# A change to a kernel

A Trainium2 kernel in Tile for eight cores. Each change is traced through the code before it is run; then its result is given, and at the end why.

## The inputs

From the reference program:

~~~python
D_MODEL = 1024
BATCH = 1
SEQ = 1024
DEPTH = 2
N_A_LAYERS = DEPTH // 2
N_B_LAYERS = DEPTH - N_A_LAYERS
A_HEADS = 8
A_HEAD_DIM = 64
A_INNER = A_HEADS * 2 * A_HEAD_DIM
B_HEADS = 16
B_KV_HEADS = 2
B_HEAD_DIM = 64
B_GROUP = B_HEADS // B_KV_HEADS
B_INNER = B_HEADS * B_HEAD_DIM
WINDOW = 128
Q_BLOCK = 128
EPS = 1e-6
ADA_STD = 0.02
kernel_name = "yoco_diffattn_swa_sink_hybrid"
_drawn_inputs = setup_float32
def setup_float32(seed: int = 0) -> dict:
    key = jax.random.key(0)
    ks = iter(jax.random.split(key, 32))
    nrm = lambda shape, std: std * jax.random.normal(next(ks), shape, dtype=jnp.float32)
    gain = lambda shape: 1.0 + nrm(shape, 0.02)
    d = D_MODEL
    kv_width = 2 * B_KV_HEADS * B_HEAD_DIM
    return {
        "x": nrm((BATCH, SEQ, d), 1.0),
        "c": nrm((BATCH, d), 1.0),
        "a_norm_g": gain((N_A_LAYERS, d)),
        "a_ada_w": nrm((N_A_LAYERS, d, 3 * d), ADA_STD),
        "a_ada_b": nrm((N_A_LAYERS, 3 * d), 0.02),
        "a_w_in": nrm((N_A_LAYERS, d, 4 * A_INNER), d ** -0.5),
        "a_q_norm_g": gain((N_A_LAYERS, A_HEAD_DIM)),
        "a_k_norm_g": gain((N_A_LAYERS, A_HEAD_DIM)),
        "a_lambda_q1": nrm((N_A_LAYERS, A_HEAD_DIM), 0.1),
        "a_lambda_k1": nrm((N_A_LAYERS, A_HEAD_DIM), 0.1),
        "a_lambda_q2": nrm((N_A_LAYERS, A_HEAD_DIM), 0.1),
        "a_lambda_k2": nrm((N_A_LAYERS, A_HEAD_DIM), 0.1),
        "a_subln_g": gain((N_A_LAYERS, 2 * A_HEAD_DIM)),
        "a_w_out": nrm((N_A_LAYERS, A_INNER, d), A_INNER ** -0.5),
        "kv_norm_g": gain((d,)),
        "kv_ada_w": nrm((d, 2 * d), ADA_STD),
        "kv_ada_b": nrm((2 * d,), 0.02),
        "w_kv": nrm((d, kv_width), d ** -0.5),
        "kv_k_norm_g": gain((B_HEAD_DIM,)),
        "b_norm_g": gain((N_B_LAYERS, d)),
        "b_ada_w": nrm((N_B_LAYERS, d, 3 * d), ADA_STD),
        "b_ada_b": nrm((N_B_LAYERS, 3 * d), 0.02),
        "b_w_in": nrm((N_B_LAYERS, d, 2 * B_INNER), d ** -0.5),
        "b_q_norm_g": gain((N_B_LAYERS, B_HEAD_DIM)),
        "b_sinks": nrm((N_B_LAYERS, B_HEADS), 0.5),
        "b_w_out": nrm((N_B_LAYERS, B_INNER, d), B_INNER ** -0.5),
    }
def setup_float32(seed=0):
    import zlib
    import numpy as np
    out = dict(_drawn_inputs(seed))
    spreads = {}
    factors = {'a_norm_g': 8.0,
     'a_ada_b': 3.403,
     'a_q_norm_g': 8.0,
     'a_k_norm_g': 8.0,
     'a_lambda_q1': 4.281,
     'a_lambda_k1': 8.0,
     'a_lambda_q2': 8.0,
     'a_subln_g': 8.0,
     'kv_norm_g': 8.0,
     'kv_ada_b': 8.0,
     'kv_k_norm_g': 8.0,
     'b_norm_g': 8.0,
     'b_ada_b': 7.593,
     'b_q_norm_g': 8.0,
     'b_sinks': 6.439}
    for name, (base, spread) in spreads.items():
        noise = np.random.default_rng([zlib.crc32(name.encode()), seed]).standard_normal(out[name].shape)
        drawn = base * np.exp(spread * noise) if base else spread * noise
        out[name] = __import__('jax').numpy.asarray(drawn.astype(out[name].dtype))
    for name, factor in factors.items():
        out[name] = (out[name] * factor).astype(out[name].dtype)
    return out
def setup_inputs():
    return {k: jnp.asarray(v).astype(jnp.bfloat16) for k, v in setup_float32(0).items()}
~~~

## The kernel

This version passes the check below. Parts that the changes do not touch are left out, as marked.

~~~python
from concourse import bass, mybir
from concourse.kernels.custom_comms.mesh import (
# ... lines 3 to 8 stand in the diff
ALU = mybir.AluOpType
ACT = mybir.ActivationFunctionType
AX = mybir.AxisListType
RG = [list(range(8))]
EPS = 1e-6
ALL = ("core_a", "core_b", "hbm")
# ... lines 15 to 23 left out
def kernel(tc, ins, outs):
    nc = tc.nc
    out = outs[0]
    pid = nc.partition_id()
    from contextlib import ExitStack
    es = ExitStack()
    with es:
        const = es.enter_context(tc.sbuf_pool(name="const", bufs=1))
        wts = es.enter_context(tc.sbuf_pool(name="wts", bufs=1))
        ps_cm = tc.psum_pool(name="psa", bufs=1)
        ps = ps_cm.__enter__()
        early_cm = tc.sbuf_pool(name="early", bufs=1)
        early = early_cm.__enter__()
# ... lines 37 to 43 stand in the diff
            return nc.sync.dma_start(
                out=w_in[:, :, j * 128:(j + 1) * 128],
                in_=ins["a_w_in"][0, :, bass.ds(pid * 128 + j * 1024, 128)].rearrange("(k p) c -> p k c", p=128),
            )
        front = tc.manual_schedule(engines={E.SP, E.PE, E.DVE, E.Activation, E.Pool})
        front.__enter__()
        x_sb = {}
        def ld_x(t):
            x_sb[t] = early.tile([128, 1024], BF, name="x_sb", bufs=5)
            return nc.sync.dma_start(out=x_sb[t][:], in_=ins["x"][0, t * 128:(t + 1) * 128, :])
        nc.scalar.dma_start(out=crow[:], in_=ins["c"][0, :].rearrange("(a p) -> a p", p=128))
        for k0 in (0, 4):
            nc.sync.dma_start(out=wada_a[:, k0:k0 + 4, :],
                              in_=ins["a_ada_w"][0, k0 * 128:k0 * 128 + 512, :].rearrange("(k p) c -> p k c", p=128))
        nc.sync.dma_start(out=x_own[:], in_=ins["x"][0, bass.ds(pid * 128, 128), :])
# ... lines 59 to 61 left out
        vrow = early.tile([12, 128], BF, name="vrow")
        vrow2 = early.tile([21, 128], BF, name="vrow2")
        srow = early.tile([1, 656], BF, name="srow")
        def load_vectors(dst, parts):
            for lo, hi, src in parts:
                nc.gpsimd.dma_start(out=dst[lo:hi, :], in_=src.rearrange("(a p) -> a p", p=128))
        def load_small():
            o = 0
            for nm, n in (("a_q_norm_g", 64), ("a_k_norm_g", 64), ("a_lambda_q1", 64), ("a_lambda_q2", 64),
                          ("a_lambda_k1", 64), ("a_lambda_k2", 64), ("a_subln_g", 128),
                          ("kv_k_norm_g", 64), ("b_q_norm_g", 64), ("b_sinks", 16)):
                src = ins[nm]
                src = src[:].unsqueeze(0) if len(src.shape) == 1 else src[0:1, :]
                nc.gpsimd.dma_start(out=srow[0:1, o:o + n], in_=src)
                o += n
        def late_loads(after):
            def ld(out, in_):
                d = nc.sync.dma_start(out=out, in_=in_)
                tc.add_manual_dep(d.ins, after.ins.name, sync_dep, reason="pace loads behind the first exchange")
            wada_b = early.tile([128, 8, 640], BF, name="wada_b", tag="wada")
            w_oa = wts.tile([128, 8, 1024], BF, name="w_oa")
            w_kv = wts.tile([128, 8, 256], BF, name="w_kv")
            w_bi = wts.tile([128, 8, 2048], BF, name="w_bi")
            for d in [ld_win(2), ld_win(3)] + [ld_x(t) for t in range(1, 8)]:
                tc.add_manual_dep(d.ins, after.ins.name, sync_dep, reason="pace loads behind the first exchange")
            ld(wada_b[:, :, 0:256], ins["kv_ada_w"][:, :].rearrange("(k p) c -> p k c", p=128))
            ld(wada_b[:, :, 256:640], ins["b_ada_w"][0].rearrange("(k p) c -> p k c", p=128))
            ld(w_oa[:], ins["a_w_out"][0].rearrange("(k p) c -> p k c", p=128))
            ld(w_kv[:], ins["w_kv"][:, :].rearrange("(k p) c -> p k c", p=128))
            for j in range(2):
                ld(w_bi[:, :, j * 1024:(j + 1) * 1024],
                   ins["b_w_in"][0, :, j * 1024:(j + 1) * 1024].rearrange("(k p) c -> p k c", p=128))
            return wada_b, w_oa, w_kv, w_bi
        idf = const.tile([128, 128], F32, name="idf")
        nc.gpsimd.memset(idf[:], 1.0)
        nc.gpsimd.affine_select(out=idf[:], in_=idf[:], pattern=[[1, 128]], base=0, channel_multiplier=-1,
                                compare_op=ALU.is_equal, fill=0.0)
        load_vectors(vrow, ((8, 11, ins["a_ada_b"][0, :]), (0, 8, ins["a_norm_g"][0, :])))
        nh = const.tile([128, 128], F32, name="nh")
        nc.vector.memset(nh[:], -0.5)
        dm = early.tile([128, 512], BF, name="dm")
        nc.vector.memset(dm[:], 0.0)
        idb = const.tile([128, 128], BF, name="idb")
        nc.vector.tensor_copy(out=idb[:], in_=idf[:])
        idh = const.tile([128, 128], F16, name="idh")
        nc.vector.tensor_copy(out=idh[:], in_=idf[:])
        ones_b = const.tile([128, 128], BF, name="ones_b")
        nc.vector.memset(ones_b[:], 1.0)
        ones_f = const.tile([2, 128], F32, name="ones_f")
        nc.vector.memset(ones_f[:], 1.0)
        ones_h = const.tile([128, 128], F16, name="ones_h")
        nc.vector.memset(ones_h[:], 1.0)
        def warm(n):
            wm = ps.tile([128, 1024], F32, name="wm", tag="s", bufs=2)
            for _ in range(n):
                nc.tensor.matmul(wm[:, 0:512], lhsT=idb[:], rhs=dm[:], start=True, stop=True)
        def rsq(dst, ss, n, width, eps=EPS):
            tmp = const.tile([128, width], F32, name="rsq_tmp", tag=f"rsq{width}", bufs=2)
            nc.gpsimd.tensor_scalar(out=tmp[:], in0=ss, scalar1=1.0 / n, scalar2=eps, op0=ALU.mult, op1=ALU.add)
            return nc.gpsimd.tensor_tensor(out=dst, in0=tmp[:], in1=nh[:, 0:width], op=ALU.pow)
        vps = ps.tile([128, 8], BF, name="vps", tag="tr", bufs=3)
# ... lines 123 to 126 left out
        nc.scalar.activation(out=cth[:], in_=cv[:], func=ACT.Tanh, scale=0.5)
        sc = const.tile([128, 8], F32, name="sc")
        nc.vector.scalar_tensor_tensor(out=sc[:], in0=cth[:], scalar=1.0, in1=cv[:], op0=ALU.add, op1=ALU.mult)
        nc.vector.tensor_scalar(out=sc[:], in0=sc[:], scalar1=0.5, scalar2=None, op0=ALU.mult)
        schl = const.tile([128, 8, 2], F16, name="schl")
        nc.vector.tensor_copy(out=schl[:, :, 0], in_=sc[:])
        nc.vector.tensor_tensor(out=schl[:, :, 1], in0=sc[:], in1=schl[:, :, 0], op=ALU.subtract)
        epst = const.tile([128, 1], F32, name="epst")
        nc.vector.memset(epst[:], EPS)
# ... lines 136 to 138 left out
        nc.vector.memset(tbl[:, 8:9], -1.0e30)
        nc.vector.memset(tbl[:, 9:16], 0.0)
        slope = const.tile([128, 1], F32, name="slope")
        flag = const.tile([128, 1], F32, name="flag")
        nc.vector.tensor_copy(out=slope[:], in_=tbl[:, bass.ds(pid, 1)])
        nc.vector.tensor_copy(out=flag[:], in_=tbl[:, bass.ds(pid + 8, 1)])
        junk = early.tile([128, 1024], BF, name="junk")
        ssx = const.tile([128, 1], F32, name="ssx")
        nc.scalar.activation(out=junk[:], in_=x_own[:], func=ACT.Square, accum_out=ssx[:])
        def columns(rows, n, name):
            vp = ps.tile([128, n], BF, name="vp", tag="tr", bufs=3)
            nc.tensor.transpose(vp[:], rows[0:n, :], idb[0:n, 0:n])
            v = const.tile([128, n], F32, name=name)
# ... lines 152 to 157 stand in the diff
                for k in range(8):
                    nc.tensor.matmul(pt[:, v, :], lhsT=w[:, k, v * 128:(v + 1) * 128], rhs=schl[:, k, :],
                                     start=(k == 0), stop=(k == 7))
            mine = const.tile([128, nv + extra], F32, name=f"mine_{name}")
            nc.vector.tensor_reduce(out=mine[:, 0:nv], in_=pt[:], axis=AX.X, op=ALU.add)
            last = nc.vector.tensor_tensor(out=mine[:, 0:nv], in0=mine[:, 0:nv], in1=bias, op=ALU.add)
            ev = const.tile([128, 8, nv + extra], F32, name=f"every_{name}")
            return mine, ev, last
        mA, evA, mA_i = ada(wada_a, 3, vec[:, 8:11], "a", 1)
        mA_i = rsq(mA[:, 3:4], ssx[:], 1024.0, 1)
# ... lines 168 to 173 stand in the diff
        nc.gpsimd.iota(biasA[:], pattern=[[1, 1024]], base=-896, channel_multiplier=-1,
                       allow_small_or_imprecise_dtypes=True)
        nc.gpsimd.affine_select(out=biasA[:], in_=biasA[:], pattern=[[-1, 1024]], base=896, channel_multiplier=1,
                                compare_op=ALU.is_ge, fill=-1.0e30)
        warm(6)
        adaA = const.tile([128, 24], F32, name="adaA")
        nc.vector.tensor_copy(out=adaA[:].rearrange("p (r f) -> p r f", r=8), in_=evA[:, :, 0:3])
        gs = const.tile([128, 8], F32, name="gs")
        nc.vector.scalar_tensor_tensor(out=gs[:], in0=adaA[:, 8:16], scalar=1.0, in1=vec[:, 0:8],
                                       op0=ALU.add, op1=ALU.mult)
        shl = const.tile([128, 8, 2], F16, name="shl")
        nc.vector.tensor_copy(out=shl[:, :, 0], in_=adaA[:, 0:8])
        nc.vector.tensor_tensor(out=shl[:, :, 1], in0=adaA[:, 0:8], in1=shl[:, :, 0], op=ALU.subtract)
        whi = wts.tile([128, 8, 512], F16, name="whi")
        wlo = wts.tile([128, 8, 256], F16, name="wlo")
        sW = const.tile([128, 512], F32, name="sW")
        srw = const.tile([2, 512], F32, name="srw")
        def shift_mm(c):
            sps = ps.tile([2, 256], F32, name="sps", tag="tr", bufs=3)
            for k in range(8):
                nc.tensor.matmul(sps[:], lhsT=shl[:, k, :], rhs=w_in[:, k, c], start=(k == 0), stop=(k == 7))
            return sps
        def shift_bc(c):
            sbp = ps.tile([128, 256], F32, name="sbp", tag="tr", bufs=3)
            nc.tensor.matmul(sbp[:], lhsT=ones_f[:], rhs=srw[:, c], start=True, stop=True)
            nc.scalar.copy(out=sW[:, c], in_=sbp[:])
        work_cm = tc.sbuf_pool(name="worka", bufs=1)
        work = work_cm.__enter__()
        xT = const.tile([128, 8, 1024], BF, name="xT")
        qkT = work.tile([128, 4, 1024], F16, name="qkT")
        vz = work.tile([128, 8, 256], F16, name="vz")
        z_sb = work.tile([128, 8, 128], F32, name="z_sb")
        oT = const.tile([128, 8, 128], F16, name="oT")
        def turn(t):
            turn_copy(t, turn_mm(t))
        def turn_mm(t):
            tp = ps.tile([128, 8, 128], BF, name="xtp", tag="tr", bufs=3)
            for k in range(8):
                nc.tensor.transpose(tp[:, k, :], x_sb[t][:, k * 128:(k + 1) * 128], idb[:])
            return tp
        def turn_copy(t, tp):
            nc.vector.tensor_copy(out=xT[:, 0:4, t * 128:(t + 1) * 128], in_=tp[:, 0:4, :])
            nc.scalar.copy(out=xT[:, 4:8, t * 128:(t + 1) * 128], in_=tp[:, 4:8, :])
        pqs = {}
        def project_mm(t):
            tok = slice(t * 128, (t + 1) * 128)
            if t in (1, 3):
                pq = ps.tile([128, 1024], F32, name="pqs", tag="s", bufs=2)
            else:
                pq = ps.tile([128, 512], F32, name="pq", tag="mm", bufs=1)
            pqs[t] = pq
            for k in range(8):
                nc.tensor.matmul(pq[:, 0:512], lhsT=xT[:, k, tok], rhs=whi[:, k, :], start=(k == 0), stop=False)
                nc.tensor.matmul(pq[:, 0:256], lhsT=xT[:, k, tok], rhs=wlo[:, k, :], start=False, stop=(k == 7))
        def first_qk():
            pqs[0] = pq = ps.tile([128, 512], F32, name="pq", tag="mm", bufs=1)
            for k in range(8):
                for w in (whi, wlo):
                    nc.tensor.matmul(pq[:, 0:256], lhsT=xT[:, k, 0:128], rhs=w[:, k, 0:256],
                                     start=(k == 0 and w is whi), stop=(k == 7 and w is wlo))
        def first_vz():
            for k in range(8):
                nc.tensor.matmul(pqs[0][:, 256:512], lhsT=xT[:, k, 0:128], rhs=whi[:, k, 256:512],
# ... lines 237 to 239 left out
        def post1(t):
# ... lines 241 to 243 left out
            nc.vector.scalar_tensor_tensor(out=qk[:], in0=pq[:, 0:256], scalar=rx, in1=sW[:, 0:256],
                                           op0=ALU.mult, op1=ALU.add)
# ... lines 246 to 248 left out
        def post1v(t):
            qk, sq = quv[t]
            rx = evA[:, t, 3:4]
            pq = pqs.pop(t)
            nc.vector.scalar_tensor_tensor(out=vz[:, t, :], in0=pq[:, 256:512], scalar=rx,
                                           in1=sW[:, 256:512], op0=ALU.mult, op1=ALU.add)
# ... lines 255 to 290 left out
        def scores(t):
            tok = slice(t * 128, (t + 1) * 128)
            L = 128 * (t + 1)
            sp = [ps.tile([128, 1024], F32, name="sp", tag="s", bufs=2) for _ in range(2)]
            for c0 in range(0, L, 512):
                c1 = min(L, c0 + 512)
                for i, (a, b) in enumerate(((0, 1), (0, 3), (2, 1))):
                    for s in range(2):
                        rows = slice(64 * s, 64 * s + 64)
# ... lines 300 to 302 left out
        def soften(t, sp):
            L = 128 * (t + 1)
            off = 1024 - L
            S = [work.tile([128, 1024], F32, name="S", bufs=4) for _ in range(2)]
# ... lines 307 to 309 left out
            for s in range(2):
# ... lines 311 to 314 left out
                nc.scalar.activation(out=ee[:, 0:L], in_=S[s][:, 0:L], func=ACT.Exp, scale=-1.0,
                                     bias=nm[:, s:s + 1], accum_out=rs[:, s:s + 1])
# ... lines 317 to 326 left out
        def attend(t, e, dgs):
            aT = work.tile([128, 8, 128], BF, name="aT", bufs=3)
            for b0 in range(0, t + 1, 4):
# ... lines 330 to 335 left out
                cp = nc.vector.tensor_copy if t >= 5 and b0 else nc.scalar.copy
# ... lines 337 to 354 left out
            to = ps.tile([128, 128], F16, name="to", tag="tr", bufs=3)
# ... lines 356 to 374 left out
        for k in range(8):
# ... lines 376 to 378 left out
            else:
                nc.scalar.activation(out=whi[:, k, 256:512], in_=w_in[:, k, 256:512], func=ACT.Copy,
                                     scale=gs[:, k:k + 1])
        sps_b = shift_mm(slice(256, 512))
# ... lines 383 to 385 left out
        shift_bc(slice(256, 512))
        bc = const.tile([128, 656], F32, name="bc")
        for lo, hi in ((0, 512), (512, 656)):
            bp = ps.tile([128, 512], F32, name="bp", tag="s", bufs=2)
            nc.tensor.matmul(bp[:, 0:hi - lo], lhsT=ones_b[0:1, :], rhs=srow[0:1, lo:hi], start=True, stop=True)
# ... lines 391 to 405 left out
        def diag(n):
            at[n] = attend(order[n], *st.pop(n))
        def value(n):
            pv[n] = attend_v(order[n], at.pop(n))
        def gated(n):
            ot[n] = attend_n(order[n], *pv.pop(n))
        def flip(n):
            attend_o(order[n], ot.pop(n))
        def score(n):
            st[n] = scores(order[n])
        for j in range(1, 8):
# ... lines 417 to 436 left out
            if j == 1:
# ... lines 438 to 441 left out
                nc.vector.tensor_reduce(out=lams[:], in_=lamt[:], axis=AX.X, op=ALU.add)
                lame = const.tile([128, 2], F32, name="lame")
                nc.scalar.activation(out=lame[:], in_=lams[:], func=ACT.Exp)
                lam = const.tile([128, 1], F32, name="lam")
                nc.vector.scalar_tensor_tensor(out=lam[:], in0=lame[:, 0:1], scalar=0.2, in1=lame[:, 1:2],
                                               op0=ALU.add, op1=ALU.subtract)
# ... lines 448 to 451 left out
                nc.vector.reciprocal(out=cf[:, 0:1], in_=lab[:])
                nc.vector.scalar_tensor_tensor(out=cf[:, 1:2], in0=lam[:], scalar=-1.0, in1=cf[:, 0:1],
                                               op0=ALU.mult, op1=ALU.mult)
                epsA = const.tile([128, 1], F32, name="epsA")
                nc.vector.scalar_tensor_tensor(out=epsA[:], in0=cf[:, 0:1], scalar=EPS, in1=cf[:, 0:1],
                                               op0=ALU.mult, op1=ALU.mult)
                sinkb = bc[:, 640:656]
# ... lines 459 to 465 stand in the diff
                vec2 = columns(vrow2, 21, "vec2")
            if 0 <= j - 4:
                diag(j - 4)
            if 0 <= j - 3:
                score(j - 3)
            if j == 4:
                mB, evB, _ = ada(wada_b, 5, vec2[:, 16:21], "b")
            if j == 6:
                tile_mesh_allgather_device(tc, evB[:], mB[:], "R p f -> S p R f", replica_groups=RG)
# ... lines 475 to 501 left out
        flip(5)
        value(6)
        gated(6)
        diag(7)
        flip(6)
# ... lines 507 to 710 stand in the diff
~~~

## The check

Each version is built for the chip and then run in the instruction-level simulator with its race detector on. The run must end, and the outputs must be finite and agree with the reference within bounds. A version can fail by a data race, a semaphore race, a deadlock, NaN or inf, wrong values, a read of memory that it has not written, or a refusal by the build. The simulator fills memory that was never written with NaN and refuses most reads of bytes that still belong to an earlier tile. Tile gives a tile its slot at its first write; tiles of one tag take their slots in the order in which the code first writes them, while other ready work may be reordered; a deadlock over slots is found when the kernel is built.

## Change 1, to the kernel above

~~~diff
--- before.py
+++ after.py
@@ -3,6 +3,7 @@
     tile_mesh_allgather_device,
     tile_mesh_alltoall_device,
 )
+from concourse.replica_groups import get_cc_xor_peer_info
 F32 = mybir.dt.float32
 F16 = mybir.dt.float16
 BF = mybir.dt.bfloat16
@@ -37,7 +38,7 @@
         E = mybir.EngineType
         sync_dep = mybir.DependencyInfo(mybir.DependencyClass.Sync, mybir.DependencyReason.DATA)
         crow = early.tile([8, 128], BF, name="crow")
-        x_own = early.tile([128, 1024], BF, name="x_own")
+        x_own = const.tile([128, 1024], BF, name="x_own")
         wada_a = early.tile([128, 8, 384], BF, name="wada_a", tag="wada")
         w_in = wts.tile([128, 8, 512], BF, name="w_in")
         def ld_win(j):
@@ -152,6 +153,19 @@
             nc.vector.tensor_copy(out=v[:], in_=vp[:])
             return v
         vec = columns(vrow, 11, "vec")
+        def gate_diags(vec24, name):
+            dg = const.tile([128, 8, 128], F16, name=name, tag="dg")
+            for k in range(8):
+                nc.scalar.activation(out=dg[:, k, :], in_=idf[:], func=ACT.Copy, scale=vec24[:, 16 + k:17 + k])
+            return dg
+        def gate_rows(dg, dst, tag, bufs):
+            for hf in range(2):
+                gp = ps.tile([128, 512], F32, name="gp", tag=tag, bufs=bufs)
+                nc.tensor.matmul(gp[:], lhsT=ones_h[:], rhs=dg[:, hf * 4:hf * 4 + 4, :].rearrange("p a b -> p (a b)"),
+                                 start=True, stop=True)
+                nc.scalar.copy(out=dst[:, hf * 512:(hf + 1) * 512], in_=gp[:])
+        gate_a = const.tile([128, 1024], F16, name="gate_a")
+        gate_b = const.tile([128, 1024], F16, name="gate_b")
         def ada(w, nv, bias, name, extra=0):
             pt = ps.tile([128, nv, 2], F32, name=f"adaps_{name}", tag="tr", bufs=3)
             for v in range(nv):
@@ -168,6 +182,14 @@
         tile_mesh_allgather_device(tc, evA[:], mA[:], "R p f -> S p R f", replica_groups=RG)
         wada_b, w_oa, w_kv, w_bi = late_loads(mA_i)
         load_small()
+        nd = const.tile([128, 256], F32, name="nd")
+        nc.gpsimd.iota(nd[:], pattern=[[1, 256]], base=-128, channel_multiplier=-1,
+                       allow_small_or_imprecise_dtypes=True)
+        nc.gpsimd.affine_select(out=nd[:], in_=nd[:], pattern=[[-1, 256]], base=128, channel_multiplier=1,
+                                compare_op=ALU.is_ge, fill=-1.0e30)
+        nc.gpsimd.affine_select(out=nd[:], in_=nd[:], pattern=[[1, 256]], base=-1, channel_multiplier=-1,
+                                compare_op=ALU.is_ge, fill=-1.0e30)
+        nc.vector.tensor_scalar(out=nd[:, 0:128], in0=nd[:, 0:128], scalar1=flag[:, 0:1], scalar2=None, op0=ALU.add)
         load_vectors(vrow2, ((0, 8, ins["kv_norm_g"][:]), (8, 16, ins["b_norm_g"][0, :]),
                              (16, 18, ins["kv_ada_b"][:]), (18, 21, ins["b_ada_b"][0, :])))
         biasA = const.tile([128, 1024], F32, name="biasA")
@@ -459,7 +481,9 @@
                 nsink = const.tile([128, 16], F32, name="nsink")
                 nc.vector.tensor_scalar(out=nsink[:], in0=sinkb, scalar1=-1.0, scalar2=None, op0=ALU.mult)
                 nc.vector.tensor_scalar(out=biasA[:], in0=biasA[:], scalar1=slope[:, 0:1], scalar2=None, op0=ALU.mult)
+                dgA = gate_diags(adaA, "dgA")
             if j == 2:
+                gate_rows(dgA, gate_a, "tr", 3)
                 gB = const.tile([128, 64], F32, name="gB")
                 nc.vector.scalar_tensor_tensor(out=gB[:], in0=bc[:, 512:576], scalar=0.125, in1=bc[:, 576:640],
                                                op0=ALU.mult, op1=ALU.mult)
@@ -507,204 +531,268 @@
         value(7)
         gated(7)
         flip(7)
-        nc.scalar.preload_act_table_set("natural_log_exp_and_others")
-        front.__exit__(None, None, None)
-        adaB = evB[:]
         kvv = const.tile([128, 16], F32, name="kvv")
-        nc.gpsimd.tensor_copy(out=kvv[:].rearrange("p (r f) -> p r f", r=8), in_=adaB[:, :, 0:2])
+        nc.vector.tensor_copy(out=kvv[:].rearrange("p (r f) -> p r f", r=8), in_=evB[:, :, 0:2])
         bvv = const.tile([128, 24], F32, name="bvv")
-        nc.gpsimd.tensor_copy(out=bvv[:].rearrange("p (r f) -> p r f", r=8), in_=adaB[:, :, 2:5])
+        nc.vector.tensor_copy(out=bvv[:].rearrange("p (r f) -> p r f", r=8), in_=evB[:, :, 2:5])
         gkv = const.tile([128, 8], F32, name="gkv")
         nc.vector.scalar_tensor_tensor(out=gkv[:], in0=kvv[:, 8:16], scalar=1.0, in1=vec2[:, 0:8],
                                        op0=ALU.add, op1=ALU.mult)
         gb = const.tile([128, 8], F32, name="gb")
         nc.vector.scalar_tensor_tensor(out=gb[:], in0=bvv[:, 8:16], scalar=1.0, in1=vec2[:, 8:16],
                                        op0=ALU.add, op1=ALU.mult)
-        isl = const.tile([128, 16], F32, name="isl")
-        for h in range(16):
-            nc.gpsimd.memset(isl[:, h:h + 1], 2.0 ** (8.0 * (h + 1) / 16))
-        nd = const.tile([128, 256], F32, name="nd")
-        nc.gpsimd.iota(nd[:], pattern=[[1, 256]], base=-128, channel_multiplier=-1,
-                       allow_small_or_imprecise_dtypes=True)
-        nc.gpsimd.affine_select(out=nd[:], in_=nd[:], pattern=[[-1, 256]], base=128, channel_multiplier=1,
-                                compare_op=ALU.is_ge, fill=-1.0e30)
-        nc.gpsimd.affine_select(out=nd[:], in_=nd[:], pattern=[[1, 256]], base=-1, channel_multiplier=-1,
-                                compare_op=ALU.is_ge, fill=-1.0e30)
-        nc.vector.tensor_scalar(out=nd[:, 0:128], in0=nd[:, 0:128], scalar1=flag[:, 0:1], scalar2=None, op0=ALU.add)
         work_cm.__exit__(None, None, None)
         early_cm.__exit__(None, None, None)
         ps_cm.__exit__(None, None, None)
         ps = es.enter_context(tc.psum_pool(name="psb", bufs=1, reuse_waits="tile"))
-        def rstd(dst, ss, n):
-            nc.scalar.activation(out=dst, in_=ss, func=ACT.Ln, scale=1.0 / n, bias=epst[:, 0:1])
-            nc.scalar.activation(out=dst, in_=dst, func=ACT.Exp, scale=-0.5)
         work = es.enter_context(tc.sbuf_pool(name="workb", bufs=1, reuse_waits="tile"))
-        xTo = work.tile([128, 8, 128], F32, name="xTo")
-        nc.vector.tensor_copy(out=xTo[:], in_=xT[:, :, bass.ds(pid * 128, 128)])
+        def mm(name, shape=(128, 512)):
+            return ps.tile(list(shape), F32, name=name, tag="mm", bufs=3)
         oA = work.tile([128, 8, 128], F16, name="oA")
         tile_mesh_alltoall_device(tc, oA[:], oT[:], "R p S f -> S p R f", replica_groups=RG)
-        hT = work.tile([128, 8, 128], F32, name="hT")
-        sqh = work.tile([128, 8, 128], BF, name="sqh")
-        for hf in range(2):
-            hp = ps.tile([128, 4, 128], F32, name="hp", tag="mm", bufs=2)
-            for k in range(4):
-                m = hf * 4 + k
-                for r in range(8):
-                    nc.tensor.matmul(hp[:, k, :], lhsT=w_oa[:, r, m * 128:(m + 1) * 128], rhs=oA[:, r, :],
-                                     start=(r == 0), stop=(r == 7))
-                nc.vector.scalar_tensor_tensor(out=hT[:, m, :], in0=hp[:, k, :], scalar=adaA[:, 16 + m:17 + m],
-                                               in1=xTo[:, m, :], op0=ALU.mult, op1=ALU.add)
-                nc.scalar.activation(out=sqh[:, m, :], in_=hT[:, m, :], func=ACT.Square)
-        ssp = ps.tile([128, 128], F32, name="ssp", tag="tr", bufs=2)
-        for m in range(8):
-            nc.tensor.matmul(ssp[:], lhsT=ones_b[:], rhs=sqh[:, m, :], start=(m == 0), stop=(m == 7))
-        rh = work.tile([128, 128], F32, name="rh")
-        rstd(rh[:], ssp[:], 1024.0)
-        hn = work.tile([128, 8, 128], F32, name="hn")
+        dgB = gate_diags(bvv, "dgB")
+        gate_rows(dgB, gate_b, "tr", 2)
+        kprev = work.tile([128, 3, 128], F16, name="kprev")
+        nc.gpsimd.memset(kprev[:], 0.0)
+        isl = const.tile([128, 16], F32, name="isl")
+        for h in range(16):
+            nc.gpsimd.memset(isl[:, h:h + 1], 2.0 ** (8.0 * (h + 1) / 16))
+        wm = ps.tile([128, 512], F32, name="wm2", tag="s", bufs=3)
+        for _ in range(6):
+            nc.tensor.matmul(wm[:], lhsT=idh[:], rhs=whi[:, 0, :], start=True, stop=True)
+        h_tok = work.tile([128, 1024], F32, name="h_tok")
+        hss = work.tile([128, 4], F32, name="hss")
+        for qd in range(4):
+            cs = slice(qd * 256, (qd + 1) * 256)
+            hp = mm("hp")
+            for r in range(8):
+                first = nc.tensor.matmul(hp[:, 0:256], lhsT=oA[:, r, :], rhs=w_oa[:, r, cs], start=(r == 0), stop=(r == 7))
+                if qd == 0 and r == 0:
+                    got_oa = first
+            ht = work.tile([128, 256], F32, name="ht", bufs=2)
+            nc.vector.tensor_tensor(out=ht[:], in0=hp[:, 0:256], in1=gate_a[:, cs], op=ALU.mult)
+            nc.vector.tensor_tensor(out=h_tok[:, cs], in0=ht[:], in1=x_own[:, cs], op=ALU.add)
+            hj = work.tile([128, 256], BF, name="hj", bufs=2)
+            nc.scalar.activation(out=hj[:], in_=h_tok[:, cs], func=ACT.Square, accum_out=hss[:, qd:qd + 1])
+        w_ob = work.tile([128, 8, 1024], BF, name="w_ob")
+        wl = nc.sync.dma_start(out=w_ob[:], in_=ins["b_w_out"][0].rearrange("(k p) c -> p k c", p=128))
+        tc.add_manual_dep(wl.ins, got_oa.ins.name, sync_dep, reason="keep the exchange ahead of the load")
+        hs1 = work.tile([128, 1], F32, name="hs1")
+        nc.vector.tensor_reduce(out=hs1[:], in_=hss[:], axis=AX.X, op=ALU.add)
+        rh = work.tile([128, 1], F32, name="rh")
+        rsq(rh[:], hs1[:], 1024.0, 1)
+        hn = work.tile([128, 1024], F16, name="hn")
         ukv = work.tile([128, 8, 128], F16, name="ukv")
         ub = work.tile([128, 8, 128], F16, name="ub")
+        tn = [ps.tile([128, 4, 128], F16, name="tn", tag="tr", bufs=2) for _ in range(2)]
+        for hf in range(2):
+            cs = slice(hf * 512, (hf + 1) * 512)
+            nc.vector.tensor_scalar(out=hn[:, cs], in0=h_tok[:, cs], scalar1=rh[:, 0:1], scalar2=None, op0=ALU.mult)
         for m in range(8):
-            nc.vector.tensor_tensor(out=hn[:, m, :], in0=hT[:, m, :], in1=rh[:], op=ALU.mult)
-            nc.vector.tensor_scalar(out=ukv[:, m, :], in0=hn[:, m, :], scalar1=gkv[:, m:m + 1],
+            nc.tensor.transpose(tn[m // 4][:, m % 4, :], hn[:, m * 128:(m + 1) * 128], idh[:])
+        for m in range(8):
+            nc.vector.tensor_scalar(out=ukv[:, m, :], in0=tn[m // 4][:, m % 4, :], scalar1=gkv[:, m:m + 1],
                                     scalar2=kvv[:, m:m + 1], op0=ALU.mult, op1=ALU.add)
-        for m in range(8):
-            nc.scalar.activation(out=ub[:, m, :], in_=hn[:, m, :], func=ACT.Identity, scale=gb[:, m:m + 1],
+            nc.scalar.activation(out=ub[:, m, :], in_=tn[m // 4][:, m % 4, :], func=ACT.Identity, scale=gb[:, m:m + 1],
                                  bias=bvv[:, m:m + 1])
-        kp = ps.tile([128, 256], F32, name="kp", tag="mm", bufs=2)
+        kp = mm("kp")
         for k in range(8):
-            nc.tensor.matmul(kp[:], lhsT=ukv[:, k, :], rhs=w_kv[:, k, :], start=(k == 0), stop=(k == 7))
-        kvx = work.tile([128, 3, 128], F16, name="kvx")
-        nc.scalar.copy(out=kvx[:, 2, :], in_=kp[:, 128:256])
-        kf = work.tile([128, 128], F32, name="kf")
-        nc.vector.tensor_copy(out=kf[:], in_=kp[:, 0:128])
-        ksq = work.tile([128, 128], F32, name="ksq")
-        nc.vector.tensor_tensor(out=ksq[:], in0=kf[:], in1=kf[:], op=ALU.mult)
-        kss = work.tile([128, 2], F32, name="kss")
-        nc.vector.tensor_reduce(out=kss[:], in_=ksq[:].rearrange("p (a b) -> p a b", a=2), axis=AX.X, op=ALU.add)
-        kr = work.tile([128, 2], F32, name="kr")
-        rstd(kr[:], kss[:], 64.0)
-        kd = work.tile([128, 4, 64], F16, name="kd")
-        for g in range(2):
-            nc.vector.scalar_tensor_tensor(out=kd[:, 2 * g, :], in0=kf[:, g * 64:(g + 1) * 64], scalar=kr[:, g:g + 1],
-                                           in1=gB[:], op0=ALU.mult, op1=ALU.mult)
-            nc.vector.tensor_copy(out=kd[:, 2 * g + 1, :], in_=kd[:, 2 * g, :])
-        tk = ps.tile([128, 2, 128], F16, name="tk", tag="tr", bufs=2)
-        for g in range(2):
-            nc.tensor.transpose(tk[:, g, :], kd[:, 2 * g:2 * g + 2, :].rearrange("p a b -> p (a b)"), idh[:])
-        nc.vector.tensor_copy(out=kvx[:, 0:2, :], in_=tk[:])
-        kve = work.tile([128, 9, 384], F16, name="kve")
-        nc.vector.memset(kve[:, 0, :], 0.0)
-        tile_mesh_allgather_device(tc, kve[:, 1:9, :], kvx[:].rearrange("p a b -> p (a b)"), "R p f -> S p R f",
-                                   replica_groups=RG)
-        w_ob = work.tile([128, 8, 1024], BF, name="w_ob")
-        kvb = work.tile([128, 3, 2, 128], F16, name="kvb")
-        nc.vector.tensor_copy(out=kvb[:, :, 1, :], in_=kvx[:])
-        kv_got = nc.vector.tensor_copy(out=kvb[:, :, 0, :],
-                              in_=kve[:, bass.ds(pid, 1), :].rearrange("p o (a b) -> p (o a) b", a=3))
-        wl = nc.sync.dma_start(out=w_ob[:], in_=ins["b_w_out"][0].rearrange("(k p) c -> p k c", p=128))
-        tc.add_manual_dep(wl.ins, kv_got.ins.name, sync_dep, reason="keep the exchange ahead of the load")
-        h_tok = work.tile([128, 1024], F32, name="h_tok")
-        qf = work.tile([128, 1024], F32, name="qf")
-        sqq = work.tile([128, 1024], F32, name="sqq", tag="hn")
-        for hf in range(2):
-            qp = ps.tile([128, 512], F32, name="qp", tag="mm", bufs=2)
+            nc.tensor.matmul(kp[:, 0:256], lhsT=ukv[:, k, :], rhs=w_kv[:, k, :], start=(k == 0), stop=(k == 7))
+        qps = []
+        def q_mm(hf):
+            qp = mm("qp")
             for k in range(8):
                 nc.tensor.matmul(qp[:], lhsT=ub[:, k, :], rhs=w_bi[:, k, hf * 512:(hf + 1) * 512],
                                  start=(k == 0), stop=(k == 7))
-            nc.scalar.activation(out=sqq[:, hf * 512:(hf + 1) * 512], in_=qp[:], func=ACT.Square)
-            nc.vector.tensor_copy(out=qf[:, hf * 512:(hf + 1) * 512], in_=qp[:])
-        qss = work.tile([128, 16], F32, name="qss")
-        nc.vector.tensor_reduce(out=qss[:], in_=sqq[:].rearrange("p (a b) -> p a b", a=16), axis=AX.X, op=ALU.add)
-        qr = work.tile([128, 16], F32, name="qr")
-        rstd(qr[:], qss[:], 64.0)
-        nc.vector.tensor_tensor(out=qr[:], in0=qr[:], in1=isl[:], op=ALU.mult)
-        qh = work.tile([128, 16, 64], F16, name="qh")
-        nc.vector.tensor_tensor(out=qh[:], in0=qf[:].rearrange("p (a b) -> p a b", a=16),
-                                in1=qr[:].unsqueeze(2).to_broadcast([128, 16, 64]), op=ALU.mult)
+            qps.append(qp)
+        q_mm(0)
+        kcur = work.tile([128, 3, 128], F16, name="kcur")
+        kss = work.tile([128, 2], F32, name="kss")
+        for g in range(2):
+            kj = work.tile([128, 64], F32, name="kj", bufs=2)
+            nc.scalar.activation(out=kj[:], in_=kp[:, g * 64:(g + 1) * 64], func=ACT.Square, accum_out=kss[:, g:g + 1])
+        nc.scalar.copy(out=kcur[:, 2, :], in_=kp[:, 128:256])
+        kr = work.tile([128, 2], F32, name="kr")
+        rsq(kr[:], kss[:], 64.0, 2)
+        kd = work.tile([128, 2, 2, 64], F16, name="kd")
+        for g in range(2):
+            nc.vector.scalar_tensor_tensor(
+                out=kd[:, g, :, :], in0=kp[:, g * 64:(g + 1) * 64].unsqueeze(1).to_broadcast([128, 2, 64]),
+                scalar=kr[:, g:g + 1], in1=gB[:].unsqueeze(1).to_broadcast([128, 2, 64]), op0=ALU.mult, op1=ALU.mult)
+        q_mm(1)
+        tk = ps.tile([128, 2, 128], F16, name="tk", tag="tr", bufs=2)
+        for g in range(2):
+            nc.tensor.transpose(tk[:, g, :], kd[:, g, :, :].rearrange("p a b -> p (a b)"), idh[:])
+        nc.vector.tensor_copy(out=kcur[:, 0:2, :], in_=tk[:])
+        with tc.collective(replica_groups=RG, shared_outs=[kprev[:]], sems=1,
+                           alternate_barrier_sems=True) as cc:
+            for arm in tc.SwitchCoreId([E.Pool], n=128):
+                r = arm.logical % 8
+                if r < 7:
+                    peer = get_cc_xor_peer_info(arm.logical, r ^ (r + 1))
+                    cc.remote_dma(kprev[:], kcur[:], remote_sem=cc.sems[0], pid=peer.peer_pid,
+                                  routing_id=peer.peer_routing_id, dma_engine_mask=peer.peer_dma_mask)
+                else:
+                    cc.wait_entry_barrier(synchronizes=[])
+                if r:
+                    came = get_cc_xor_peer_info(arm.logical ^ r ^ (r - 1), r ^ (r - 1)).peer_dma_mask.bit_count()
+                    cc.wait_inc(cc.sems[0], came, acquire=[kprev[:]])
         qT = work.tile([128, 8, 128], F16, name="qT")
-        tqb = ps.tile([128, 8, 128], F16, name="tqb", tag="tr", bufs=2)
-        for j in range(8):
-            nc.tensor.transpose(tqb[:, j, :], qh[:, 2 * j:2 * j + 2, :].rearrange("p a b -> p (a b)"), idh[:])
-        nc.vector.tensor_copy(out=qT[:], in_=tqb[:])
+        qhs = []
+        def q_norm(hf):
+            sqq = work.tile([128, 512], F32, name="sqq", bufs=2)
+            nc.scalar.activation(out=sqq[:], in_=qps[hf][:], func=ACT.Square)
+            qss = work.tile([128, 8], F32, name="qss", bufs=2)
+            nc.vector.tensor_reduce(out=qss[:], in_=sqq[:].rearrange("p (a b) -> p a b", a=8), axis=AX.X, op=ALU.add)
+            qr = work.tile([128, 8], F32, name="qr", bufs=2)
+            rsq(qr[:], qss[:], 64.0, 8)
+            nc.vector.tensor_tensor(out=qr[:], in0=qr[:], in1=isl[:, hf * 8:hf * 8 + 8], op=ALU.mult)
+            qh = work.tile([128, 8, 64], F16, name="qh", bufs=2)
+            nc.vector.tensor_tensor(out=qh[:], in0=qps[hf][:].rearrange("p (a b) -> p a b", a=8),
+                                    in1=qr[:].unsqueeze(2).to_broadcast([128, 8, 64]), op=ALU.mult)
+            qhs.append(qh)
+        def q_turn(hf):
+            tqb = ps.tile([128, 4, 128], F16, name="tqb", tag="tr", bufs=2)
+            for j in range(4):
+                nc.tensor.transpose(tqb[:, j, :], qhs[hf][:, 2 * j:2 * j + 2, :].rearrange("p a b -> p (a b)"), idh[:])
+            nc.scalar.copy(out=qT[:, hf * 4:hf * 4 + 4, :], in_=tqb[:])
         zsb = work.tile([128, 1024], F32, name="zsb")
-        for hf in range(2):
-            cs = slice(hf * 512, (hf + 1) * 512)
-            zp = ps.tile([128, 512], F32, name="zp", tag="mm", bufs=2)
+        def z_mm(hf):
+            zp = mm("zp")
             for k in range(8):
                 nc.tensor.matmul(zp[:], lhsT=ub[:, k, :], rhs=w_bi[:, k, 1024 + hf * 512:1024 + (hf + 1) * 512],
                                  start=(k == 0), stop=(k == 7))
             zt = work.tile([128, 512], F32, name="zt", bufs=2)
             nc.scalar.activation(out=zt[:], in_=zp[:], func=ACT.Tanh, scale=0.5)
-            nc.vector.scalar_tensor_tensor(out=zsb[:, cs], in0=zt[:], scalar=1.0, in1=zp[:], op0=ALU.add, op1=ALU.mult)
-        for hf in range(2):
-            hp2 = ps.tile([128, 512], F32, name="hp2", tag="mm", bufs=2)
-            for k in range(4):
-                nc.tensor.transpose(hp2[:, k * 128:(k + 1) * 128], hT[:, hf * 4 + k, :], idf[:])
-            nc.scalar.copy(out=h_tok[:, hf * 512:(hf + 1) * 512], in_=hp2[:])
-        gate_bc = work.tile([128, 1024], F32, name="gate_bc")
-        for hf in range(2):
-            gp = ps.tile([128, 512], F32, name="gp", tag="mm", bufs=2)
-            for k in range(4):
-                m = hf * 4 + k
-                dg = work.tile([128, 128], F16, name="dg", bufs=2)
-                nc.gpsimd.tensor_scalar(out=dg[:], in0=idf[:], scalar1=bvv[:, 16 + m:17 + m], scalar2=None, op0=ALU.mult)
-                nc.tensor.matmul(gp[:, k * 128:(k + 1) * 128], lhsT=ones_h[:], rhs=dg[:], start=True, stop=True)
-            nc.scalar.copy(out=gate_bc[:, hf * 512:(hf + 1) * 512], in_=gp[:])
+            nc.vector.scalar_tensor_tensor(out=zsb[:, hf * 512:(hf + 1) * 512], in0=zt[:], scalar=1.0, in1=zp[:],
+                                           op0=ALU.add, op1=ALU.mult)
+        q_norm(0)
+        z_mm(0)
+        q_norm(1)
+        q_turn(0)
+        z_mm(1)
+        q_turn(1)
         nmb = work.tile([128, 16], F32, name="nmb")
         lb = work.tile([128, 16], F32, name="lb")
-        ob = [ps.tile([128, 512], F32, name=f"ob{i}", tag="mm", bufs=2) for i in range(2)]
-        for h in range(16):
-            g = h // 8
-            rows = slice((h % 2) * 64, (h % 2) * 64 + 64)
-            sp = ps.tile([128, 512], F32, name="spb", tag="s", bufs=4)
-            nc.tensor.matmul(sp[:, 0:256], lhsT=qT[rows, h // 2, :],
-                             rhs=kvb[rows, g, :, :].rearrange("p a b -> p (a b)"), start=True, stop=True)
-            Sb = work.tile([128, 256], F32, name="Sb", bufs=3)
-            nc.vector.tensor_tensor_reduce(out=Sb[:], in0=sp[:, 0:256], in1=nd[:], scale=-(2.0 ** (-8.0 * (h + 1) / 16)),
-                                           scalar=nsink[:, h:h + 1], op0=ALU.add, op1=ALU.min,
-                                           accum_out=nmb[:, h:h + 1])
-            eb = work.tile([128, 256], F16, name="eb", bufs=3)
-            nc.scalar.activation(out=eb[:], in_=Sb[:], func=ACT.Exp, scale=-1.0, bias=nmb[:, h:h + 1],
-                                 accum_out=lb[:, h:h + 1])
-            tp = ps.tile([128, 2, 128], F16, name="tpb", tag="tr", bufs=2)
-            for b in range(2):
-                nc.tensor.transpose(tp[:, b, :], eb[:, b * 128:(b + 1) * 128], idh[:])
-            pT = work.tile([128, 2, 128], F16, name="pT", bufs=3)
-            if h % 2:
-                nc.scalar.copy(out=pT[:], in_=tp[:])
-            else:
-                nc.vector.tensor_copy(out=pT[:], in_=tp[:])
-            for b in range(2):
-                nc.tensor.matmul(ob[g][:, (h % 8) * 64:(h % 8) * 64 + 64], lhsT=pT[:, b, :],
-                                 rhs=kvb[:, 2, b, g * 64:(g + 1) * 64], start=(b == 0), stop=(b == 1))
-        es_ = work.tile([128, 16], F32, name="es_")
-        nc.vector.tensor_tensor(out=es_[:], in0=nmb[:], in1=sinkb, op=ALU.add)
-        nc.scalar.activation(out=es_[:], in_=es_[:], func=ACT.Exp)
-        nc.vector.tensor_tensor(out=lb[:], in0=lb[:], in1=es_[:], op=ALU.add)
+        ofin = work.tile([128, 1024], F16, name="ofin")
+        ofT = work.tile([128, 8, 128], F16, name="ofT")
+        y = work.tile([128, 4, 256], BF, name="y")
+        yall = wts.tile([128, 4, 8, 256], BF, name="yall", tag="w_bi")
+        ebs, pts, yps = {}, {}, []
+        ob = [mm("ob0"), mm("ob1")]
+        def b_scores(p):
+            g = p // 4
+            sps = [ps.tile([128, 512], F32, name="spb", tag="s", bufs=3) for _ in range(2)]
+            for b, src in ((0, kprev), (1, kcur)):
+                for i in range(2):
+                    rows = slice(i * 64, i * 64 + 64)
+                    nc.tensor.matmul(sps[i][:, b * 128:(b + 1) * 128], lhsT=qT[rows, p, :], rhs=src[rows, g, :],
+                                     start=True, stop=True)
+            ebs[p] = []
+            for i in range(2):
+                h = 2 * p + i
+                Sb = work.tile([128, 256], F32, name="Sb", bufs=4)
+                nc.vector.tensor_tensor_reduce(out=Sb[:], in0=sps[i][:, 0:256], in1=nd[:],
+                                               scale=-(2.0 ** (-8.0 * (h + 1) / 16)),
+                                               scalar=nsink[:, h:h + 1], op0=ALU.add, op1=ALU.min,
+                                               accum_out=nmb[:, h:h + 1])
+                eb = work.tile([128, 256], F16, name="eb", bufs=6)
+                nc.scalar.activation(out=eb[:], in_=Sb[:], func=ACT.Exp, scale=-1.0, bias=nmb[:, h:h + 1],
+                                     accum_out=lb[:, h:h + 1])
+                ebs[p].append(eb)
+        def b_turn(p):
+            tp = ps.tile([128, 4, 128], F16, name="tpb", tag="tr", bufs=2)
+            for i, eb in enumerate(ebs.pop(p)):
+                for b in range(2):
+                    nc.tensor.transpose(tp[:, 2 * i + b, :], eb[:, b * 128:(b + 1) * 128], idh[:])
+            pT = work.tile([128, 4, 128], F16, name="pT", bufs=3)
+            cp = nc.scalar.copy if p % 3 == 2 else nc.vector.tensor_copy
+            cp(out=pT[:], in_=tp[:])
+            pts[p] = pT
+        def b_value(p):
+            g = p // 4
+            pT = pts.pop(p)
+            for i in range(2):
+                c = (2 * p + i) % 8 * 64
+                for b, src in ((0, kprev), (1, kcur)):
+                    nc.tensor.matmul(ob[g][:, c:c + 64], lhsT=pT[:, 2 * i + b, :], rhs=src[:, 2, g * 64:(g + 1) * 64],
+                                     start=(b == 0), stop=(b == 1))
         rl = work.tile([128, 16], F32, name="rl")
-        nc.vector.reciprocal(out=rl[:], in_=lb[:])
-        nc.vector.tensor_scalar(out=rl[:], in0=rl[:], scalar1=0.5, scalar2=None, op0=ALU.mult)
-        ofin = work.tile([128, 1024], F16, name="ofin")
-        for hf in range(2):
-            on = work.tile([128, 8, 64], F32, name="on", bufs=2)
-            nc.vector.tensor_tensor(out=on[:], in0=ob[hf][:].rearrange("p (a b) -> p a b", a=8),
-                                    in1=rl[:, hf * 8:(hf + 1) * 8].unsqueeze(2).to_broadcast([128, 8, 64]), op=ALU.mult)
-            nc.vector.tensor_tensor(out=ofin[:, hf * 512:(hf + 1) * 512], in0=on[:].rearrange("p a b -> p (a b)"),
-                                    in1=zsb[:, hf * 512:(hf + 1) * 512], op=ALU.mult)
-        ofT = work.tile([128, 8, 128], F16, name="ofT")
-        tf = ps.tile([128, 8, 128], F16, name="tf", tag="tr", bufs=2)
-        for j in range(8):
-            nc.tensor.transpose(tf[:, j, :], ofin[:, j * 128:(j + 1) * 128], idh[:])
-        nc.vector.tensor_copy(out=ofT[:], in_=tf[:])
-        y = work.tile([128, 1024], BF, name="y")
-        for hf in range(2):
-            cs = slice(hf * 512, (hf + 1) * 512)
-            yp = ps.tile([128, 512], F32, name="yp", tag="mm", bufs=2)
-            for k in range(8):
-                nc.tensor.matmul(yp[:], lhsT=ofT[:, k, :], rhs=w_ob[:, k, cs], start=(k == 0), stop=(k == 7))
-            yt = work.tile([128, 512], F32, name="yt", bufs=2)
-            nc.vector.tensor_tensor(out=yt[:], in0=yp[:], in1=gate_bc[:, cs], op=ALU.mult)
-            nc.vector.tensor_tensor(out=y[:, cs], in0=yt[:], in1=h_tok[:, cs], op=ALU.add)
-        yall = wts.tile([128, 8, 1024], BF, name="yall", tag="w_bi")
-        tile_mesh_allgather_device(tc, yall[:], y[:], "R p f -> S p R f", replica_groups=RG)
-        nc.sync.dma_start(out=out[0].rearrange("(r p) f -> p r f", p=128), in_=yall[:])
+        def b_finish(p0, p1):
+            hs = slice(2 * p0, 2 * p1)
+            n = 2 * (p1 - p0)
+            g = p0 // 4
+            c0 = (2 * p0) % 8 * 64
+            cs = slice(p0 * 128, p1 * 128)
+            es_ = work.tile([128, n], F32, name="es_", tag=f"es{n}", bufs=2)
+            nc.vector.tensor_tensor(out=es_[:], in0=nmb[:, hs], in1=sinkb[:, hs], op=ALU.add)
+            nc.scalar.activation(out=es_[:], in_=es_[:], func=ACT.Exp)
+            nc.vector.tensor_tensor(out=rl[:, hs], in0=lb[:, hs], in1=es_[:], op=ALU.add)
+            nc.vector.reciprocal(out=rl[:, hs], in_=rl[:, hs])
+            on = work.tile([128, n, 64], F32, name="on", tag=f"on{n}", bufs=2)
+            nc.vector.scalar_tensor_tensor(out=on[:], in0=ob[g][:, c0:c0 + 64 * n].rearrange("p (a b) -> p a b", a=n),
+                                           scalar=0.5, in1=rl[:, hs].unsqueeze(2).to_broadcast([128, n, 64]),
+                                           op0=ALU.mult, op1=ALU.mult)
+            nc.vector.tensor_tensor(out=ofin[:, cs], in0=on[:].rearrange("p a b -> p (a b)"),
+                                    in1=zsb[:, cs], op=ALU.mult)
+        def b_flip(p0, p1):
+            tf = ps.tile([128, 4, 128], F16, name="tf", tag="tr", bufs=2)
+            for j in range(p0, p1):
+                nc.tensor.transpose(tf[:, j - p0, :], ofin[:, j * 128:(j + 1) * 128], idh[:])
+            nc.scalar.copy(out=ofT[:, p0:p1, :], in_=tf[:, 0:p1 - p0, :])
+        def b_out(hf, k0, k1):
+            if k0 == 0:
+                yps.append(mm("yp"))
+            for k in range(k0, k1):
+                nc.tensor.matmul(yps[hf][:], lhsT=ofT[:, k, :], rhs=w_ob[:, k, hf * 512:(hf + 1) * 512],
+                                 start=(k == 0), stop=(k == 7))
+        def b_store(hf):
+            for qd in (2 * hf, 2 * hf + 1):
+                c = (qd % 2) * 256
+                cs = slice(qd * 256, (qd + 1) * 256)
+                yt = work.tile([128, 256], F32, name="yt", bufs=2)
+                nc.vector.tensor_tensor(out=yt[:], in0=yps[hf][:, c:c + 256], in1=gate_b[:, cs], op=ALU.mult)
+                nc.vector.tensor_tensor(out=y[:, qd, :], in0=yt[:], in1=h_tok[:, cs], op=ALU.add)
+        for p in range(8 + 2):
+            if p < 8:
+                b_scores(p)
+            if 0 <= p - 1 < 8:
+                b_turn(p - 1)
+            if 0 <= p - 2 < 8:
+                b_value(p - 2)
+            if p == 6:
+                b_finish(0, 4)
+            if p == 7:
+                b_flip(0, 4)
+                b_out(0, 0, 4)
+            if p == 8:
+                b_finish(4, 6)
+                b_out(1, 0, 4)
+        b_flip(4, 6)
+        b_finish(6, 8)
+        b_out(0, 4, 6)
+        b_out(1, 4, 6)
+        b_flip(6, 8)
+        b_out(0, 6, 8)
+        b_store(0)
+        b_out(1, 6, 8)
+        b_store(1)
+        with tc.collective(replica_groups=RG, shared_outs=[yall[:]], sems=4,
+                           alternate_barrier_sems=True) as cc:
+            for arm in tc.SwitchCoreId([E.Pool], n=128):
+                r = arm.logical % 8
+                if r:
+                    peer = get_cc_xor_peer_info(arm.logical, r)
+                    for qd in range(4):
+                        cc.remote_dma(yall[:, qd, r, :], y[:, qd, :], remote_sem=cc.sems[qd], pid=peer.peer_pid,
+                                      routing_id=peer.peer_routing_id, dma_engine_mask=peer.peer_dma_mask)
+                else:
+                    cc.wait_entry_barrier(synchronizes=[])
+                    for qd in range(4):
+                        n = sum(get_cc_xor_peer_info(arm.logical ^ k, k).peer_dma_mask.bit_count() for k in range(1, 8))
+                        cc.wait_inc(cc.sems[qd], n, acquire=[yall[:, qd]])
+        for qd in range(4):
+            cs = slice(qd * 256, (qd + 1) * 256)
+            nc.sync.dma_start(out=out[0, 0:128, cs], in_=y[:, qd, :])
+            nc.sync.dma_start(out=out[0, 128:1024, cs].rearrange("(r p) f -> p r f", p=128), in_=yall[:, qd, 1:8, :])
+        front.__exit__(None, None, None)
~~~

### Trace

**Step 1. Inventory, hunk by hunk.**
- Import of `get_cc_xor_peer_info`.
- `x_own` moves from `early` to `const` (2048 B per partition).
- New helpers `gate_diags` (const tag "dg", one slot) and `gate_rows`; new `gate_a` and `gate_b`, F16 [128,1024].
- `nd` is built right after the first allgather instead of late.
- j==1 adds `dgA`; j==2 adds `gate_rows(dgA, gate_a, "tr", 3)`.
- Tail: rewritten token-major. PSUM tags are "mm" 3, "s" 3, "tr" 2. The K/V allgather becomes a neighbour send into `kprev`. The final allgather becomes sends to r = 0 with four semaphores. `front.__exit__` moves to the end, `rstd` gives way to `rsq`, and `yall` is [128,4,8,256] on tag "w_bi".

**Step 2. Is the A gate the same number?** `adaA` is laid out "p (r f)", 8 ranks by 3, so chunks 16 to 23 are the gate. The removed code used `adaA[:, 16 + m:17 + m]`, and `gate_diags` reads `vec24[:, 16 + k:17 + k]`. For k=0, `dg[:,0,:]` is diag(gate[0:128]); ones.T @ diag puts gate[j] in column j of every row. Half hf=1 takes k=4..7 into columns 512..1023. F16 rounding is small here. `gp` is 2048 B, one bank. `dgB` takes the single "dg" slot after the j==2 matmuls have read `dgA`, which precede it in the code.

**Step 3. Output projection.** `hp[tok, c]` sums over r of `oA[:, r, :]` transposed times `w_oa[:, r, cs]`. That is the removed product transposed. `ht = hp * gate_a`, plus `x_own`, is the own token block, the same rows as `xT[:, :, pid*128...]`. `x_own` must outlive `early_cm.__exit__`, and its move to `const` does that. `accum_out=hss[:, qd:qd+1]` fills four columns, all reduced into `hs1`.

**Step 4. Do names survive removal?** `rstd`, `adaB`, `hT`, `xTo`, `kve` and `kvb` have no printed reader left. `rsq` reads `nh[:, 0:width]` with widths 1, 2 and 8, all inside 128. Its inputs `hs1`, `kss` and `qss` are SBUF, so GpSimd never touches PSUM.

**Step 5. PSUM bank count and rotation.** 3+3+2 = 8 banks. For "mm": hp 0,1,2,0; kp 1; qp0 2; qp1 0; zp0 1; zp1 2; ob0 1; ob1 0; yp0 2; yp1 1. zp0 needs kp's readers (kj, kcur, kd), all earlier. zp1 needs qp0, read in `q_norm(0)`. ob0 needs zp0, read in `z_mm(0)`. yp1 is first written at p==8 and needs ob0, whose only reader `b_finish(0, 4)` is at p==6. No queue waits on something behind itself.

**Step 6. The other tags under fixed order.** "s": wm2 0, then p=0 takes 1,2; p=1 takes 0,1; p=2 takes 2,0. Each is freed by its DVE reduce. "tr": two gp, two tn, tk, tqb, tqb, then tpb with tf at p==7, and two more tf after the loop. Each is drained by a copy, or for tn by the writes of `ukv` and `ub`, written before its slot's next user. `eb` with six buffers holds at most four live; `pT` with three holds at most two.

**Step 7. Accumulation bits.** The Trainium skill's PSUM page says `first_mm` clears the whole bank's bits, so could interleaving lose a partial sum? In `b_value` each 64-column group is its b=0,1 pair back to back; nothing starts between. In `b_scores` every matmul is start and stop. yp0 and yp1 are interleaved (k 0-3, 4-5, 6-7) but lie in different banks, with start only at k=0. Row tiles 0:64 and 64:128 write `sps[0]` and `sps[1]`, separate banks. No partial sum is lost.

**Step 8. Partial finish.** At p==6, values 0..4 are done, so ob0 is complete. At p==8, value 6 is done, and `b_finish(4, 6)` reads heads 8..11, columns 0:256 of ob1. `b_value(7)` then writes columns 384:512 of the same bank; the two are of one tensor, so the tracked bank overlap orders PE and DVE. `b_finish(6, 8)` follows p=9. `rl[:, hs]` and `zsb[:, cs]` match: p0=6 gives columns 768:1024.

**Step 9. Operand rules.** `kd`: kp (PSUM) with gB in SBUF. `on`: ob with rl. `qh`: qp with qr. `zsb`: zt with zp. There is one PSUM tensor in each. F16 reads from PSUM are allowed, and only transposes write F16 there.

**Step 10. Neighbour exchange.** For r=0 the xor is 1, peer 1, no wait. For r=3 the xor is 7, peer 4; it waits for core 2's count, `came` from logical^3^2. For r=7 there is no send, `wait_entry_barrier`, then a wait for core 6. Each sender sends before it waits, so the chain has no cycle. `kprev` is zeroed before entry. Core 0 keeps zeros and `flag` masks that half of `nd`. `flag` is written before `nd` is adjusted. On Pool the `rsq` for `kr` precedes the block and those of `q_norm` follow it, so kcur never depends on an instruction behind the wait. One semaphore has one sender and one wait for its full count.

**Step 11. Final exchange.** Core r writes `yall[:, qd, r, :]` on core 0. Core 0 waits per qd for the sum over k=1..7, the full count. The slot's earlier tile `w_bi` is last read in `z_mm(1)`; `shared_outs=[yall[:]]` with the entry barrier holds the writes back. Core 0 stores y to rows 0:128 and slots 1:8 to rows 128:1024, which are right. Cores 1..7 store their own y as rows 0:128 and read `yall` slots that nobody writes there; the bytes are old w_bi weights. Does the check see that? On those cores the output is plainly not the reference. The printed lines do not show whose output is compared, nor how `shared_outs` marks ownership. The arrangement is only meaningful if core 0's output counts, and then the open point is the stale-tile rule.

**Step 12. Space.** `const` grows about 9 KiB while the front pools live and `early` shrinks 2 KiB. Parts of `worka` are left out, so the total cannot be formed.

**Step 13. Weighing.** The arithmetic, banks, slots and semaphore counts close. The riskiest new access is the store from `yall[:, qd, 1:8, :]`; on core 0 it is closed by `cc.wait_inc(cc.sems[qd], n, acquire=[yall[:, qd]])`, while on the other cores no wait or write closes it. If it fails, a stale read there is the likely form. The forecast is a pass, with that reservation.

Verdict before the run: it passes the check (chance of passing: 66 in 100).

### Result

The version read memory that it had not written, or went out of bounds.

~~~text
concourse.bass_interp.WorkerFailure: Worker process crashed during simulation: 2 (exit code 1), 4 (exit code 1), 6 (exit code 1)
Worker 2 raised RuntimeError: Attempt to read data for sbuf tensor yall_1899 (id: 314) accessed memory that's potentially conflicting with
- w_bi_229 (line 85, id: 41)
(The other workers' errors are in this exception's `raised`, and on stderr.)
~~~

## Trying a fix

Step 11 found it. Worker 2 is refused a read of `yall_1899` over `w_bi_229` (line 85): only core 0 receives slots 1 to 7, yet every core stores them. Each core must receive all eight token blocks, as `out` was filled before; zeroing slots would only hide missing data.

~~~diff
--- before.py
+++ after.py
@@ -678,5 +678,5 @@
         ofT = work.tile([128, 8, 128], F16, name="ofT")
         y = work.tile([128, 4, 256], BF, name="y")
-        yall = wts.tile([128, 4, 8, 256], BF, name="yall", tag="w_bi")
+        yall = wts.tile([128, 8, 1024], BF, name="yall", tag="w_bi")
         ebs, pts, yps = {}, {}, []
         ob = [mm("ob0"), mm("ob1")]
@@ -778,21 +778,6 @@
         b_out(1, 6, 8)
         b_store(1)
-        with tc.collective(replica_groups=RG, shared_outs=[yall[:]], sems=4,
-                           alternate_barrier_sems=True) as cc:
-            for arm in tc.SwitchCoreId([E.Pool], n=128):
-                r = arm.logical % 8
-                if r:
-                    peer = get_cc_xor_peer_info(arm.logical, r)
-                    for qd in range(4):
-                        cc.remote_dma(yall[:, qd, r, :], y[:, qd, :], remote_sem=cc.sems[qd], pid=peer.peer_pid,
-                                      routing_id=peer.peer_routing_id, dma_engine_mask=peer.peer_dma_mask)
-                else:
-                    cc.wait_entry_barrier(synchronizes=[])
-                    for qd in range(4):
-                        n = sum(get_cc_xor_peer_info(arm.logical ^ k, k).peer_dma_mask.bit_count() for k in range(1, 8))
-                        cc.wait_inc(cc.sems[qd], n, acquire=[yall[:, qd]])
-        for qd in range(4):
-            cs = slice(qd * 256, (qd + 1) * 256)
-            nc.sync.dma_start(out=out[0, 0:128, cs], in_=y[:, qd, :])
-            nc.sync.dma_start(out=out[0, 128:1024, cs].rearrange("(r p) f -> p r f", p=128), in_=yall[:, qd, 1:8, :])
+        tile_mesh_allgather_device(tc, yall[:], y[:].rearrange("p a b -> p (a b)"), "R p f -> S p R f",
+                                   replica_groups=RG)
+        nc.sync.dma_start(out=out[0].rearrange("(r p) f -> p r f", p=128), in_=yall[:])
         front.__exit__(None, None, None)
~~~

The allgather writes all eight slots of `yall` on every core, and the store waits for it, so no byte of `w_bi` is read. The tile keeps 8192 elements per partition, and `y` flattens to 1024 in column order. The exchange has the shape of the earlier passing one. The remaining risk is a fault hidden by the crash, chiefly in the hand-written neighbour exchange or the entry barriers next to this collective. Chance of passing: 77 in 100.

The patched version passed the check.

The pass confirms that the refused reads are gone once every core's `yall` is filled by an allgather; the patched version was not run on a chip. The patch cures the fault. It gives up the per-quarter delivery to core 0 on four semaphores, the split stores, and the direct store of each core's own `y`. "Each core must receive all eight token blocks" is not shown: neither run tells whose output is compared. The first kernel gathered on every core.

## Why change 1 failed

The deciding rule is the check's refusal of a read of bytes that still belong to an earlier tile. In arms that announce no count, the join supplies the difference, and that padding brings no data. Before the change, `tile_mesh_allgather_device(tc, yall[:], y[:], ...)` wrote the whole of `yall` on every core.

On a chip, the load of `w_bi` filled those bytes, so the DMA would read finite weights; core 0's data is as sound as in the patched version. By the code, only the checker objects.

The trace in hindsight. Step 11 reached the place and then let it go: "read `yall` slots that nobody writes there; the bytes are old w_bi weights. Does the check see that?" The printed check answers that question, and `tag="w_bi"` makes `yall` the later tile. The step left open how `shared_outs` marks ownership, although nothing printed lets it stand for a write on cores that receive nothing. Step 13 said that no wait or write closes the access on the other cores, then forecast a pass. The store comes after the join, so there too it waits for the padded count; what is missing is the write.

Step 6 says that each "s" tile is freed by its DVE reduce. `wm2` has no reader; its slot passes on after its own matmuls, which stand earlier on the same engine as the next tile's, so the rotation still closes.

Step 10 has each core but core 0 wait inside the block and keeps the `rsq` calls clear of "the wait". As written here, `cc.wait_inc` itself executes nothing and does not hold Pool; this core's later reads and writes of the buffer in `acquire=` wait for the count.

Step 12 says `const` grows about 9 KiB. `nd` and its 1 KiB were already in `const` before the change, so the printed lines give about 8 KiB: 4 for the two gates, 2 for tag "dg" and 2 for `x_own`.

To carry over. When an all-core gather into a tile becomes a send to one core, check on each other core who writes the tile before the reads that every core still executes. In a reused slot the check refuses such a read.
